# A change to a kernel

A Trainium2 kernel in raw Bass. Each change is traced through the code before it is run; then its result is given, and at the end why.

## The inputs

From the reference program:

~~~python
D_MODEL = 1024
BATCH = 1
SEQ = 512
DEPTH = 1
CTX_LEN = 256
GRID_W = 64
EPS = 1e-6
MIX_WIDTH = D_MODEL
GLA_WIDTH = MIX_WIDTH // 2
DIFF_WIDTH = MIX_WIDTH - GLA_WIDTH
GLA_HEADS = 4
GLA_DV = GLA_WIDTH // GLA_HEADS
GLA_DK = GLA_DV // 2
GLA_QK = GLA_HEADS * GLA_DK
GLA_GATE_RANK = 16
GLA_GATE_NORM = 16.0
GLA_CHUNK = 64
DIFF_HEADS = 4
DIFF_DV = DIFF_WIDTH // DIFF_HEADS
DIFF_DH = DIFF_DV // 2
ROPE_BASE = 10000.0
ROPE_AXIS_DIM = DIFF_DH // 2
Q_BLOCK = 128
FFN_HIDDEN = ((8 * D_MODEL // 3 + 255) // 256) * 256
IN_SIZES = (GLA_QK, GLA_QK, GLA_WIDTH, GLA_WIDTH, 2 * GLA_GATE_RANK, DIFF_WIDTH, DIFF_WIDTH, DIFF_WIDTH)
W_IN_COLS = sum(IN_SIZES)
POOL_WINDOWS = (2, 4, 8, 16)
N_POOL_GROUPS = len(POOL_WINDOWS)
POOL_GROUP_DIM = D_MODEL // 8
POOL_W = N_POOL_GROUPS * POOL_GROUP_DIM
FOX_HEADS = 8
FOX_HEAD_DIM = 64
FOX_W = FOX_HEADS * FOX_HEAD_DIM
OFF_POOL = 0
OFF_Q = OFF_POOL + POOL_W
OFF_K = OFF_Q + FOX_W
OFF_V = OFF_K + FOX_W
OFF_F = OFF_V + FOX_W
def setup_inputs(seed=0):
    out = dict(first_inputs(seed))
    for name, value in second_inputs(seed + 1).items():
        if name != "x":
            out[name + "_2"] = value
    return out
def setup_inputs(seed=0):
    import zlib
    import numpy as np
    out = dict(_drawn_inputs(seed))
    spreads = {}
    factors = {'b_mod': 3.4,
     'norm1_g': 7.922,
     'gla_gate_bias': 7.413,
     'gla_norm_g': 8.0,
     'diff_q_norm_g': 8.0,
     'diff_k_norm_g': 8.0,
     'diff_lambda_q': 7.992,
     'diff_lambda_k': 7.442,
     'diff_norm_g': 64.0,
     'norm2_g': 7.656,
     'conv_b_2': 64.0,
     'mix_pre_g_2': 8.0,
     'mix_post_g_2': 8.0,
     'b_forget_2': 4.08,
     'pool_scale_2': 8.0,
     'w_fox_br_2': 2.722,
     'xa_pre_g_2': 8.0,
     'xa_post_g_2': 26.093,
     'mem_g_2': 8.0,
     'ffn_pre_g_2': 8.0,
     'ffn_post_g_2': 28.455}
    for name, (base, spread) in spreads.items():
        noise = np.random.default_rng([zlib.crc32(name.encode()), seed]).standard_normal(out[name].shape)
        drawn = base * np.exp(spread * noise) if base else spread * noise
        out[name] = __import__('jax').numpy.asarray(drawn.astype(out[name].dtype))
    for name, factor in factors.items():
        out[name] = (out[name] * factor).astype(out[name].dtype)
    return out
~~~

## The kernel

This version passes the check below. Parts that the changes do not touch are left out, as marked.

~~~python
import itertools
import math
from collections import namedtuple
from contextlib import ExitStack
import numpy as np
import concourse.bass as bass
from concourse import mybir
F32 = mybir.dt.float32
F32R = mybir.dt.float32r
U8 = mybir.dt.uint8
ALU = mybir.AluOpType
ACT = mybir.ActivationFunctionType
AX = mybir.AxisListType
D = 1024
S = 512
# ... lines 16 to 26 left out
        ("b_forget_2", 1), ("lam_q", 2), ("lam_k", 2)]
VCOL = {}
_at = 0
for _n, _c in VECS:
# ... lines 31 to 37 stand in the diff
        plan.append((key, w, c0, cn, k0, nk, raw))
    def mt(key, w, c0, nk, cn=128):
        for k0 in range(0, nk, 8):
            add(key + (k0,), w, c0, cn, k0, min(8, nk - k0))
    def tok(key, w, c0):
        for k0 in range(0, 8, 2):
            add(key + (k0,), w, c0, 512, k0, 2)
    tok(("gv",), "w_in", 512)
    mt(("gd",), "w_in", 1536, 8, 32)
    for i in range(2):
        mt(("gk", i), "w_in", 256 + 128 * i, 8)
    tok(("dv",), "w_in", 2592)
    for i in range(4):
        mt(("dk", i), "w_in", 2080 + 128 * i, 8)
    for i in range(2):
        mt(("gq", i), "w_in", 128 * i, 8)
    for i in range(4):
        mt(("gr", i), "w_in", 1024 + 128 * i, 8)
    for i in range(4):
        mt(("dq", i), "w_in", 1568 + 128 * i, 8)
    for m in range(8):
        mt(("wo", m), "w_out", 128 * m, 8)
    for half in range(2):
        if half == 0:
            tok(("f1w",), "w_ffn_in", (0, FF))
        for j in range(11 * half + (0 if half else 2), 11 * half + 11):
            mt(("f1g", j), "w_ffn_in", 128 * j, 8)
            mt(("f1u", j), "w_ffn_in", FF + 128 * j, 8)
# ... lines 66 to 70 left out
    for i in range(4):
        mt(("zq", i), "w_in_2", 512 + 128 * i, 8)
        mt(("zk", i), "w_in_2", 1024 + 128 * i, 8)
    for i in range(4):
        mt(("zu", i), "w_in_2", 128 * i, 8)
    for m in range(8):
        mt(("gp", m), "w_in_2", 2056 + 128 * m, 8)
        if m == 0:
            add(("pw",), "pool_w_2", 0, 128, 0, 4)
        mt(("pb", m), "w_pool_br_2", 128 * m, 4)
    for m in range(8):
        mt(("gf", m), "w_in_2", 3080 + 128 * m, 8)
    for m in range(8):
        mt(("fb", m), "w_fox_br_2", 128 * m, 4)
    for m in range(8):
        mt(("mo", m), "w_mix_out_2", 128 * m, 8)
    for m in range(4):
        mt(("mk", m), "w_xkv_2", 128 * m, 8)
    tok(("mv",), "w_xkv_2", 512)
    tok(("xq",), "w_xq_2", 0)
    for m in range(8):
        mt(("xo", m), "w_xo_2", 128 * m, 4)
    for half in range(2):
        if half == 0:
            tok(("f2w",), "w_up_2", (0, FF))
        for j in range(11 * half + (0 if half else 2), 11 * half + 11):
            mt(("f2g", j), "w_up_2", 128 * j, 8)
            mt(("f2u", j), "w_up_2", FF + 128 * j, 8)
# ... lines 99 to 106 stand in the diff
        self.e = e
        self.met = {}
    def wait_ge(self, sem, value):
        if value > self.met.get(id(sem), 0):
            self.met[id(sem)] = value
            self.e.wait_ge(sem, value)
Sems = namedtuple("Sems", [
    "cc", "vec", "cm", "x", "const", "out",
    "hi", "lo_v", "lo_g", "used",
    "act", "dve",
# ... lines 117 to 123 stand in the diff
    "hnq", "hnt", "hnc", "hns", "hng", "hnv", "hno",
    "lsub", "lexp", "lmul", "lp", "lat", "hop", "hosq", "hov", "mg", "rsilu",
    "kqh", "kql", "fqh", "fql", "cbp", "cbs", "sc", "mx", "ng", "ex", "drec", "dnl", "dw", "fst", "pwv", "pwg",
    "tp", "ta", "pv", "dev", "dsq", "dft", "dfh", "dfl", "mixh", "mixl", "ofh", "ofl",
# ... lines 128 to 131 left out
class Order:
    def __init__(self, names):
        self.value = {n: i + 1 for i, n in enumerate(names)}
    def __getitem__(self, name):
        return self.value[name]
JOBS = (["ctx", "x"] + [f"dk{i}{p}" for i in range(4) for p in "xc"] + ["h0", "h1", "dq0", "dq1", "dq2", "dq3",
        "h2", "h3", "d0", "d1", "d2", "d3", "norm2", "mixpre", "mem", "mixpost", "xapre", "xapost", "ffnpre", "ffnpost"])
def build(nc, ap, out):
# ... lines 140 to 146 stand in the diff
            return ctx.enter_context(nc.semaphore(name))
        def place(name, shape, dt, at):
            with ExitStack() as own:
                own.enter_context(nc.sbuf_tensor(name + "_at", [128, at // 4], F32))
                return own.enter_context(nc.sbuf_tensor(name, [128] + list(shape), dt))
# ... lines 152 to 160 left out
        ident = fix("ident", [128])
        ones = fix("ones", [128])
        bones = fix("bones", [128])
# ... lines 164 to 169 left out
        gup = fix("gup", [512])
        modv = fix("modv", [48, 2])
        gsv = fix("gsv", [4, 8])
        small = fix("small", [64])
# ... lines 174 to 178 left out
        R = [fix(f"R{i}", [512]) for i in range(2)]
# ... lines 180 to 188 left out
        def work(name, shape, dt, kb):
            assert kb * KB + int(np.prod(shape)) * 4 <= WN, (name, kb, WN / KB)
            return place(name, shape, dt, W0 + int(kb * KB))
        def over_x(name, shape, kb):
            return place(name, shape, F32, XT0 + kb * KB)
        def bank(b, n=512, c=0):
            return pall[:, 512 * b + c:512 * b + c + n]
        def v(name, i=0, n=1):
            c = VCOL[name][0] + i
            return vec[:, c:c + n]
        def f(a):
            return a.bitcast(F32)
        def win(a):
# ... lines 202 to 215 stand in the diff
        hch = work("hch", [8, 256], F32R, 32)
        hcl = work("hcl", [8, 256], F32R, 40)
        Kd = work("Kd", [4, 768], F32, 48)
        Vd = work("Vd", [6, 512], F32, 60)
# ... lines 220 to 230 left out
        S_ = work("S_", [2, 2, 4, 128], F32, 40)
# ... lines 232 to 236 left out
        AT = work("AT", [2, 512], F32, 122)
        Kh = [work(f"Kh{i}", [768], F32R, a) for i, a in enumerate((94, 72))]
        Kl = [work(f"Kl{i}", [768], F32R, a + 3) for i, a in enumerate((94, 72))]
        Qh = [work(f"Qh{i}", [512], F32R, a + 6) for i, a in enumerate((94, 72))]
        Ql = [work(f"Ql{i}", [512], F32R, a + 8) for i, a in enumerate((94, 72))]
# ... lines 242 to 244 left out
        PT = [work(f"PT{i}", [6, 128], F32, a) for i, a in enumerate((88, 91, 44))]
        acc = work("acc", [512], F32, 124)
# ... lines 247 to 268 left out
        cb = [work(f"cb{i}", [512], F32, 118 + 2 * i) for i in range(2)] + [R[1], tmp[3]]
# ... lines 270 to 291 left out
        MT = [work(f"MT{i}", [2, 128], F32, 20 + i) for i in range(3)]
        h5h = work("h5h", [8, 512], F32R, 0)
        h5l = work("h5l", [8, 512], F32R, 16)
        ch = work("ch", [11, 512], F32R, 32)
        cl = work("cl", [11, 512], F32R, 54)
# ... lines 297 to 303 stand in the diff
        offs = [0]
        for (_, _, _, cn, _, nk, _) in plan:
            offs.append(offs[-1] + 128 * cn * nk)
        on_pool = {1, 2} | set(range(J[("dk", 2, 0)], J[("wo", 0, 0)] + 1))
        lo_count = [sum((i in on_pool) == (j in on_pool) for i in range(j + 1)) for j in range(len(plan))]
        def lo_done(j):
            return (s.lo_g if j in on_pool else s.lo_v), lo_count[j]
        def cols(j):
            return plan[j][3] * plan[j][5]
        NORMS = ([("A", i) for i in range(16)] + [("n2", i) for i in range(8)] + [("mixpre", i) for i in range(8)]
                 + [("mem", i) for i in range(8)] + [("xapre", i) for i in range(8)] + [("ffnpre", i) for i in range(8)])
        nt_at = Order(NORMS)
        by_pool = {(n, i) for n in ("mixpre", "xapre", "ffnpre") for i in range(1, 8, 2)}
        ml_at = Order([n for n in NORMS if n not in by_pool])
# ... lines 318 to 326 stand in the diff
                 ("gk", 1, 0): (15, 18), ("dv", 0): (18, 21), ("dv", 2): (21, 24), ("dv", 4): (24, 27),
                 ("dv", 6): (27, 32)}
        fills = []
        for half in range(2):
# ... lines 331 to 337 left out
        at = {n: i % 8 for i, n in enumerate(fills)}
# ... lines 339 to 342 left out
        for i, n in enumerate(p[:2] for p in parts if p[2] == 0):
# ... lines 344 to 348 left out
        at |= {n: i % 8 for i, n in enumerate(fills)}
        fills = [("xo", m) for m in range(8)] + ["xapost", "ffnpre"]
        for half in range(2):
# ... lines 352 to 356 left out
        at |= {n: i % 8 for i, n in enumerate(fills)}
# ... lines 358 to 376 left out
        def _(e):
            w = Waits(e)
            def load(j):
                if j >= 4:
                    w.wait_ge(*lo_done(j - 4))
                src = ap["weights"][offs[j]:offs[j + 1]].rearrange("(p n) -> p n", p=128)
                e.dma_start(raw[j % 4][:, 0:cols(j)], src).then_inc(s_raw[j % 4], 16)
# ... lines 384 to 390 stand in the diff
                if n == 8:
                    e.dma_start(xT[:, :, :], ap["x"]).then_inc(s.x, 16)
                if n == 12:
# ... lines 394 to 396 left out
            for dst, name in consts:
                e.dma_start(dst, ap[name]).then_inc(s.const, 16)
            for j in range(4, NU):
# ... lines 400 to 405 left out
        def _(e):
            w = Waits(e)
            a = itertools.count(1).__next__
            table = ["silu"]
            made = [0]
            def use_exp():
                if table[0] != "exp":
                    e.preload_act_table_set("natural_log_exp_and_others")
                    table[0] = "exp"
            def hi(upto):
                for j in range(made[0], min(upto + 1, NU)):
# ... lines 417 to 422 left out
            def root(name, m, n, dim):
# ... lines 424 to 426 left out
                w.wait_ge(s.p_sum, k)
                e.activation(r, m, ACT.Ln, bias=eps, scale=1.0 / dim).then_inc(s.act, 1)
# ... lines 429 to 433 left out
            def square_of(g, k, x):
                if k == 0:
                    e.activation(acc[:, :], x, ACT.Square).then_inc(s.sqa, 1)
                    return
# ... lines 438 to 451 stand in the diff
                elif q >= 4:
                    w.wait_ge(s.sqs, adds(q - 4))
                dst = tmp[q % 4] if q % 8 else first
                e.activation(dst[:, 0:n], src[:, q % 8, :], ACT.Square).then_inc(s.sq, 1)
            w.wait_ge(s.g_const, 1)
# ... lines 457 to 462 stand in the diff
                w.wait_ge(s.mt, nt_at["A", i])
                e.activation(dst, tmp[i % 4][:, 0:n], ACT.Identity, bias=modv[:, k, ctx_:ctx_ + 1]).then_inc(s.mh, 1)
                if i in (1, 3, 7):
                    hi(i // 3)
            def load_mods(i0, i1):
                for i in range(i0, min(i1, 32)):
                    w.wait_ge(s.md, i - 3)
                    e.dma_start(mraw[i % 4][:, :], ap["wmod"][16 + i]).then_inc(s_m[4 + i % 4], 16)
            def gate(i):
# ... lines 472 to 474 left out
                e.activation(G1[:, :], bank(2, 768), ACT.Identity, bias=v("gla_gate_bias", 2 * z + hp)).then_inc(s.g1, 1)
# ... lines 476 to 481 left out
                e.activation(G2[:, :], G2[:, :], ACT.Ln, bias=1.0).then_inc(s.gl, 1)
            w.wait_ge(s.mt, nt_at["A", 14])
# ... lines 484 to 494 left out
            e.activation(small[:, 4:6], bank(6, 2), ACT.Exp).then_inc(s.lam_a, 1)
# ... lines 496 to 510 left out
            w.wait_ge(s.g_const, 3)
# ... lines 512 to 526 left out
            def key_squares(i):
                b = 2 * (i % 2)
                used(("dk", i, 0))
                if i:
                    w.wait_ge(s.p_sum, job[f"dk{i - 1}x"])
                e.activation(tmp[0][:, :], bank(b), ACT.Square).then_inc(s.hnq, 1)
                if i:
                    w.wait_ge(s.p_sum, job[f"dk{i - 1}c"])
# ... lines 535 to 588 left out
            def query_square(i):
                used(("dq", i, 0))
                w.wait_ge(s.p_sum, job[f"dq{i - 1}" if i else "dk3x"])
# ... lines 592 to 612 left out
            e.activation(rS[:, :, :], rS[:, :, :], ACT.Silu).then_inc(s.rsilu, 1)
# ... lines 614 to 712 left out
            def split_norm(name, h_, bias=None):
                for k in range(8):
                    w.wait_ge(s.mt, nt_at[name, k])
                    if bias is None:
                        e.activation(h_[:, k, :], tmp[k % 4][:, :], ACT.Copy).then_inc(s.mh, 1)
                    else:
                        e.activation(h_[:, k, :], tmp[k % 4][:, :], ACT.Identity, bias=bias(k)).then_inc(s.mh, 1)
            split_norm("n2", h2h, lambda k: modv[:, 24 + k, 0:1])
            for half in range(2):
                for jj in range(11 * half, 11 * half + 11):
# ... lines 723 to 732 left out
                    e.activation(tmp[jj % 2][:, :], ffn_bank("f1w", ("f1g", "f1u"), 0, jj), ACT.Silu).then_inc(s.sil, 1)
# ... lines 734 to 759 left out
            e.activation(tmp[0][0:8, :], bank(at["zf"])[0:8, :], ACT.Identity, bias=v("b_forget_2")[0:8, :]).then_inc(s.zfb, 1)
# ... lines 761 to 766 left out
            e.activation(tmp[1][0:8, :], tmp[1][0:8, :], ACT.Ln, bias=1.0).then_inc(s.zfl, 1)
# ... lines 768 to 805 left out
            def fox_sums(h):
# ... lines 807 to 811 left out
                e.activation(cb[h % 4][:, :], bank(4 if h == 1 else 5), ACT.Copy).then_inc(s.cbs, 1)
# ... lines 813 to 825 left out
            for t in range(18):
# ... lines 827 to 831 left out
                if t < 16:
                    for i in (2 * t, 2 * t + 1):
# ... lines 834 to 838 left out
                        e.activation(p, p, ACT.Exp, bias=sd[:, c + 1:c + 2], accum_out=sd[:, c + 2:c + 3]).then_inc(s.ex, 1)
# ... lines 840 to 867 left out
            def mem_part(i):
                w.wait_ge(s.mt, nt_at["mem", i])
# ... lines 870 to 900 left out
            for k in range(8):
                w.wait_ge(s.mt, nt_at["xapre", k])
# ... lines 903 to 936 left out
            def conv(i, b, col):
# ... lines 938 to 941 left out
                e.activation(tmp[i % 4][:, :], b, ACT.Identity, bias=v("conv_b_2", col), scale=v("conv_w_2", 88 + col)).then_inc(s.ca, 1)
# ... lines 943 to 977 left out
        def _(e):
# ... lines 979 to 991 left out
            def newton(name, m, n, dim):
# ... lines 993 to 995 left out
                e.scalar_tensor_tensor(W[:, 0:n], m, EPS * dim, W[:, 0:n], ALU.add, ALU.mult).then_inc(s.rsum, 1)
# ... lines 997 to 1001 left out
            def add_square(g, k):
                if 1 <= k <= 6:
                    w.wait_ge(s.sqa, 8 * g + k + 1)
                    w.wait_ge(s.sqadd, 6 * g + k - 1)
                    e.tensor_tensor(acc[:, :], acc[:, :], tmp[(k - 1) % 3][:, :], ALU.add).then_inc(s.sqadd, 1)
            for q in range(16):
                if q % 8:
                    n, sum_ = (256, acc_c) if q < 8 else (512, acc)
                    w.wait_ge(s.sq, q + 1)
                    w.wait_ge(s.sqs, adds(q) - 1)
                    e.tensor_tensor(sum_[:, 0:n], sum_[:, 0:n], tmp[q % 4][:, 0:n], ALU.add).then_inc(s.sqs, 1)
# ... lines 1013 to 1023 stand in the diff
                                           ALU.mult).then_inc(s.dve, 1)
                d()
                w.wait_ge(s.dve, d())
            def first_norm(i):
# ... lines 1028 to 1030 left out
                w.wait_ge(s.p_sum, job["x"])
                e.scalar_tensor_tensor(tmp[i % 4][:, 0:n], (cmT if c else xT)[:, k, :], gsv[:, c, k:k + 1],
                                       inv("ctx" if c else "x", n), ALU.mult, ALU.mult).then_inc(s.mt, 1)
            def first_rest(i):
# ... lines 1035 to 1037 left out
                e.scalar_tensor_tensor((hcl if c else hxl)[:, k, :], tmp[i % 4][:, 0:n], modv[:, k, c:c + 1],
                                       f((hch if c else hxh)[:, k, :]), ALU.add, ALU.subtract).then_inc(s.ml, 1)
# ... lines 1040 to 1049 left out
            w.wait_ge(s.cb, 3)
            def dots2(key):
                for i in range(*DOTS2[key]):
                    w.wait_ge(s_m[4 + i % 4], 16 * (i // 4 + 2))
                    r = mraw[i % 4][:, :]
                    e.tensor_tensor_reduce(r, r, cbx[:, :], 1.0, 0.0, ALU.mult, ALU.add,
                                           accum_out=modv[:, 16 + i, 0:1]).then_inc(s.md, 1)
            def gate(i):
# ... lines 1058 to 1062 left out
                e.scalar_tensor_tensor(G2[:, :], G2[:, :], -0.0625, G1[:, :], ALU.mult, ALU.add).then_inc(s.dve, 1)
                w.wait_ge(s.dve, d())
                last = win(Fc[:, z, hp, :])[:, :, 127]
                if z == 0:
                    e.tensor_tensor_scan(Fc[:, 0, hp, :], rmask[:, :], G2[:, :], 0.0, ALU.mult, ALU.add).then_inc(s.dve, 1)
                    w.wait_ge(s.dve, d())
                    e.tensor_copy(totb[:, 0, hp, :], last).then_inc(s.tot, 1)
                else:
                    e.tensor_tensor(G1[:, 1:768], G2[:, 0:767], rmask[:, 1:768], ALU.mult).then_inc(s.dve, 1)
# ... lines 1072 to 1074 left out
                    e.tensor_tensor_scan(Fc[:, 1, hp, :], rmask[:, :], G1[:, :], 0.0, ALU.mult, ALU.add).then_inc(s.dve, 1)
                    w.wait_ge(s.dve, d())
                    e.tensor_tensor(totb[:, 1, hp, :], last, win(G2[:, :])[:, :, 127], ALU.add).then_inc(s.tot, 1)
# ... lines 1078 to 1080 left out
            e.tensor_tensor(small[:, 2:4], v("lam_q", 0, 2), v("lam_k", 0, 2), ALU.mult).then_inc(s.lam_v, 1)
            w.wait_ge(s.lam_a, 1)
            e.tensor_tensor(small[:, 6:7], small[:, 5:6], small[:, 4:5], ALU.subtract).then_inc(s.dve, 1)
            w.wait_ge(s.dve, d())
            e.tensor_scalar(small[:, 7:8], small[:, 6:7], -LAM_INIT, None, ALU.add).then_inc(s.lam_v, 1)
# ... lines 1086 to 1092 left out
            def key_gap(hp):
                w.wait_ge(s.md, 32)
# ... lines 1095 to 1128 left out
            def state(i):
# ... lines 1130 to 1135 left out
                for k in range(1, 5):
                    to = own if k == 1 else S_[:, z, hp, order[k + 1], :]
                    frm = own if k <= 2 else S_[:, z, hp, order[k], :]
                    add = bank(6, 128, 128 * k) if k < 4 else bank(7, 128)
                    w.wait_ge(s.stv, 5 * i + k)
                    e.scalar_tensor_tensor(to, frm, dect[:, z, hp, order[k]:order[k] + 1], add, ALU.mult,
                                           ALU.add).then_inc(s.stv, 1)
# ... lines 1143 to 1176 left out
            def level_scores(n):
                hp, lev = n // 8, n % 8
                for sub in range(2):
                    src, dst = win(bank(6 + sub)), win(AT[:, sub, :])
# ... lines 1181 to 1185 left out
                    else:
                        w.wait_ge(s.g_const, 3)
                        w.wait_ge(s.lat, 2 * (n - 1) + sub + 1)
                        m = lmask[:, lev - 1, :].unsqueeze(1).to_broadcast([128, 4, 128])
                        e.copy_predicated(dst, m, src).then_inc(s.lat, 1)
# ... lines 1191 to 1208 left out
            for n in range(16):
# ... lines 1210 to 1213 left out
                if n == 9:
                    out_norm(0)
                    w.wait_ge(s.const, CONST)
                    e.tensor_tensor(modv[:, 16:48, 0], modv[:, 16:48, 0], v("b_mod", 16, 32), ALU.add).then_inc(s.mod2, 1)
                    w.wait_ge(s.mod2, 1)
                    e.scalar_tensor_tensor(gsv[:, 2, :], modv[:, 32:40, 0], 1.0, v("norm2_g", 0, 8), ALU.add,
                                           ALU.mult).then_inc(s.mod2, 1)
# ... lines 1221 to 1259 left out
            for n in range(20):
# ... lines 1261 to 1264 left out
                if 1 <= n <= 16:
# ... lines 1266 to 1270 left out
                    e.scalar_tensor_tensor(e0[:, :], e0[:, :], sd[:, col + 3:col + 4], e1[:, :], ALU.mult,
                                           ALU.add).then_inc(s.dw, 1)
# ... lines 1273 to 1289 left out
            w.wait_ge(s.mod2, 2)
            for m in range(8):
                lo(J[("wo", m, 0)] + 2)
                used(("wo", m, 0))
                e.scalar_tensor_tensor(xT[:, m, :], bank(m % 6), modv[:, 16 + m, 0:1], xT[:, m, :], ALU.mult,
                                       ALU.add).then_inc(s.xw, 1)
# ... lines 1296 to 1298 left out
            def second_norm(k):
# ... lines 1300 to 1302 left out
                e.scalar_tensor_tensor(tmp[k % 4][:, :], xT[:, k, :], gsv[:, 2, k:k + 1], r, ALU.mult, ALU.mult).then_inc(s.mt, 1)
# ... lines 1304 to 1312 left out
            for half in range(2):
# ... lines 1314 to 1327 left out
                for m in range(8):
# ... lines 1329 to 1331 left out
                    e.scalar_tensor_tensor(xT[:, m, :], bank(at["f1d", half, m]), modv[:, 40 + m, 0:1], xT[:, m, :], ALU.mult,
                                           ALU.add).then_inc(s.xw, 1)
                    if half:
                        add_square(1, m)
            def pre_norm(name, gain, h_, l_, units=()):
                for k in range(9):
                    if k < 8:
# ... lines 1339 to 1341 left out
                        e.scalar_tensor_tensor(tmp[k % 4][:, :], xT[:, k, :], v(gain, k), r, ALU.mult, ALU.mult).then_inc(s.mt, 1)
# ... lines 1343 to 1361 left out
            e.tensor_tensor_scan(cT[0:8, :], tmp[0][0:8, :], tmp[0][0:8, :], 0.0, ALU.add, ALU.bypass).then_inc(s.idb, 1)
# ... lines 1363 to 1376 left out
            for i in range(4):
# ... lines 1378 to 1380 left out
                for j in range(i + 1):
# ... lines 1382 to 1384 left out
                    e.tensor_tensor(s_[:, g:512], cur[:, g:512], cur[:, 0:512 - g], ALU.add).then_inc(s.dve, 1)
# ... lines 1386 to 1464 left out
            for m in range(8):
# ... lines 1466 to 1469 left out
                for i in ((), (0,), (1,), (2,), (3,), (4,), (5, 6), (7,))[m]:
# ... lines 1471 to 1474 left out
                    e.scalar_tensor_tensor(t, memT[:, i, :], v("mem_g_2", i), r, ALU.mult, ALU.mult).then_inc(s.mt, 1)
                    w.wait_ge(s.mh, nt_at["mem", i])
                    e.tensor_tensor(MNl[:, i, :], t, f(MNh[:, i, :]), ALU.subtract).then_inc(s.ml, 1)
            def post(g, name, gain, mid=None):
                for k in range(8):
# ... lines 1480 to 1483 left out
                    if k % 3:
                        w.wait_ge(s.yn, post0[g] + k + 1)
                        e.tensor_tensor(xT[:, k, :], xT[:, k, :], y1[:, k, :], ALU.add).then_inc(s.xw, 1)
# ... lines 1487 to 1532 left out
            def conv(i, b, col):
                t = tmp[i % 4][:, :]
                w.wait_ge(s.ca, i + 1)
                e.scalar_tensor_tensor(t[:, 1:512], b[:, 0:511], v("conv_w_2", 44 + col), t[:, 1:512], ALU.mult,
                                       ALU.add).then_inc(s.dve, 1)
                w.wait_ge(s.dve, d())
                e.scalar_tensor_tensor(t[:, 2:512], b[:, 0:510], v("conv_w_2", col), t[:, 2:512], ALU.mult,
                                       ALU.add).then_inc(s.cv, 1)
            for half in range(2):
# ... lines 1542 to 1556 left out
                for m in range(8):
                    lo(J[("f2d", half, m, 8)] + 2)
                    if half:
                        used(("f2d", 1, m, 8))
                        w.wait_ge(s.y, 16 + m + 1)
                        e.tensor_tensor(y1[:, m, :], y1[:, m, :], bank(at["f2d", 1, m]), ALU.add).then_inc(s.yn, 1)
# ... lines 1563 to 1566 left out
        def _(e):
# ... lines 1568 to 1572 left out
            e.memset(eps, EPS).then_inc(s.g_const, 1)
            e.memset(ones[:, :], 1.0).then_inc(s.g_const, 1)
# ... lines 1575 to 1577 left out
            e.tensor_copy(lmask[:, :, :], lmf[:, :, :]).then_inc(s.g_const, 1)
            def rotated(i, dst):
# ... lines 1580 to 1583 left out
                e.tensor_tensor(dst, tmp[2][:, :], tmp[3][:, :], ALU.add).then_inc(s.hno, 1)
# ... lines 1585 to 1635 left out
            def add_y(g, y0):
                for k in range(0, 8, 3):
                    w.wait_ge(s.yn, y0 + k + 1)
                    e.tensor_tensor(xT[:, k, :], xT[:, k, :], y1[:, k, :], ALU.add).then_inc(s.xg, 1)
# ... lines 1640 to 1646 left out
            for m in range(8):
                w.wait_ge(s.mr, 8 + m + 1)
                e.tensor_tensor(merged[:, m, :], merged[:, m, :], tmp[m % 2][:, :], ALU.add).then_inc(s.gadd, 1)
# ... lines 1650 to 1660 left out
        def _(e):
            w = Waits(e)
            freed = {b: [] for b in range(8)}
            def fill(b):
                for sem_, value in freed[b]:
                    w.wait_ge(sem_, value)
# ... lines 1667 to 1670 left out
            def gemm(keys, outs, ready, nk=8, between=None):
                k = 0
                for key in keys:
                    j = J[key]
                    a, b = unit(j)
                    for kk in range(plan[j][5]):
                        ready(k)
                        for o_, xh, xl in outs:
                            e.matmul(o_, a[:, kk, :], xh(k), start=(k == 0), stop=False)
                            e.matmul(o_, a[:, kk, :], xl(k), start=False, stop=False)
                            mm = e.matmul(o_, b[:, kk, :], xh(k), start=False, stop=(k == nk - 1))
                        k += 1
                        if kk == plan[j][5] - 1:
                            mm.then_inc(s.used, 1)
                        if between and k == 4:
                            between()
            def wide(name, banks, xh, xl, ready):
                for k in range(8):
# ... lines 1689 to 1691 left out
                    for i, o_ in enumerate(banks):
# ... lines 1693 to 1697 left out
                        mm = e.matmul(bank(o_), b[:, k % 2, c], xh(k), start=False, stop=(k == 7))
                    if k % 2:
                        mm.then_inc(s.used, 1)
            def tokens(name, k, banks, xh, xl, ready):
                j = J[(name, k)]
                a, b = unit(j)
                for kk in range(2):
                    for i, o_ in enumerate(banks):
                        if k + kk == 0:
                            fill(o_)
                        ready(k + kk, i)
                        h_, l_ = xh(k + kk, i), xl(k + kk, i)
                        e.matmul(bank(o_), h_, a[:, kk, :], start=(k + kk == 0), stop=False)
# ... lines 1711 to 1739 stand in the diff
                w.wait_ge(s.ml, ml_at["A", 2 * k + (i > 3)])
            def rows(a, c):
                return lambda k, i: a[:, k, 128 * i:128 * i + 128] if i < 4 else c[:, k, 128 * i - 512:128 * i - 384]
            x_part = (lambda k: hxh[:, k, :], lambda k: hxl[:, k, :])
            c_part = (lambda k: hch[:, k, :], lambda k: hcl[:, k, :])
            def gate(i):
# ... lines 1746 to 1748 left out
                w.wait_ge(s.dn, 1)
                w.wait_ge(s.const, CONST)
                e.matmul(bank(2), gup[0:32, c:c + 128], down[0:32, 0:512], start=True, stop=True)
                e.matmul(bank(3, 256), gup[0:32, c:c + 128], down[0:32, 512:768], start=True, stop=True).then_inc(s.gp, 1)
# ... lines 1753 to 1760 stand in the diff
            fill(6)
            gemm([("gd", 0)], [(bank(6)[0:32, :],) + x_part, (bank(7, 256)[0:32, :],) + c_part], xc_ready)
            freed[6] = freed[7] = [(s.dn, 1)]
            for i in range(2):
# ... lines 1765 to 1772 left out
            for i, b in enumerate((4, 5, 6, 7, 0, 1)):
                freed[b] = [(s.vg, 6 + i + 1)]
            def turn_keys(i):
# ... lines 1776 to 1779 left out
                for k, win_ in enumerate(windows[z][:5]):
                    to = bank(6, 128, 128 * k) if k < 4 else bank(7, 128)
                    t = e.transpose(to, ktd[:, hp, 128 * win_:128 * win_ + 128], ident[:, :])
# ... lines 1783 to 1785 left out
            def key_sums(i):
# ... lines 1787 to 1789 left out
                e.matmul(bank(4), bones[:, :], tmp[0][:, :], start=True, stop=True).then_inc(s.p_sum, 1)
                w.wait_ge(s.hnq, 2 * i + 2)
                e.matmul(bank(5, 256), bones[:, :], tmp[1][:, 0:256], start=True, stop=True).then_inc(s.p_sum, 1)
                freed[4] = [(s.rsum, job[f"dk{i}x"])]
                freed[5] = [(s.rsum, job[f"dk{i}c"])]
            def state(i):
# ... lines 1796 to 1799 left out
                for k, win_ in enumerate(windows[z][:5]):
                    to = bank(6, 128, 128 * k) if k < 4 else bank(7, 128)
                    for sub in range(2):
                        h = 2 * hp + sub
                        mm = e.matmul(to[64 * sub:64 * sub + 64, :], ktok[z][:, k, hp, 64 * sub:64 * sub + 64],
                                      Vg[:, win_, 128 * h:128 * h + 128], start=True, stop=True)
                mm.then_inc(s.up, 1)
# ... lines 1807 to 1826 left out
            def level(n):
# ... lines 1828 to 1837 left out
                for k in range(4):
                    c = slice(128 * k, 128 * k + 128)
                    for sub in range(2):
                        p = slice(64 * sub, 64 * sub + 64)
                        mm = e.matmul(bank(6 + sub, 128, 128 * k), lh[p, c], rh[p, c], start=True, stop=True)
                        if k == 3:
                            mm.then_inc(s.lp, 1)
                for sub in range(2):
                    freed[6 + sub] = [(s.lat, 2 * n + sub + 1)]
            def head_out(h):
# ... lines 1848 to 1854 left out
                for k in range(4):
# ... lines 1856 to 1859 left out
                    mm = e.matmul(to, S_[p, 1, hp, k, :], qin[p, 1, hp, c], start=False, stop=True)
                mm.then_inc(s.hop, 1)
                freed[b] = [(s.hov, h + 1)]
            def sums(name, came, value, mat, src, b):
                fill(b)
                w.wait_ge(came, value)
                e.matmul(bank(b), mat[:, :], src[:, :], start=True, stop=True).then_inc(s.p_sum, 1)
# ... lines 1867 to 1901 left out
            for n in range(21):
# ... lines 1903 to 1913 left out
                if n < 16:
                    i, h, qt = diff_units[n]
                    qs = slice(128 * qt, 128 * qt + 128)
                    for c in (1, 0):
# ... lines 1918 to 1923 left out
                        for c0, c1 in ((0, 512), (512, 768)):
# ... lines 1925 to 1927 left out
                            mm = e.matmul(to, q1, Kh[h % 2][p, c0:c1], start=False, stop=True)
                        mm.then_inc(s.sc, 1)
                        freed[b] = freed[b + 1] = [(s.mx, 2 * n + 2 - c), (s.ex, 2 * n + 2 - c)]
                if 0 <= n - 4 < 16:
# ... lines 1932 to 1938 left out
                    for k in range(6):
                        mm = e.matmul(bank(b)[:, qs], Vd[:, k, 128 * h:128 * h + 128], PT[i % 3][:, k, :],
                                      start=(k == 0), stop=(k == 5))
                    mm.then_inc(s.pv, 1)
# ... lines 1943 to 1951 left out
            def square_sums(g, name, b):
# ... lines 1953 to 1956 left out
                e.matmul(bank(b), ones[:, :], tmp[3][:, :], start=False, stop=True).then_inc(s.p_sum, 1)
# ... lines 1958 to 2000 left out
            for i in range(4):
# ... lines 2002 to 2004 left out
                if i == 0:
# ... lines 2006 to 2008 left out
                    for qt in range(4):
                        mm = e.matmul(bank(b, 8, 8 * qt), cT[0:8, 128 * qt:128 * qt + 128], ident[0:8, 0:8], start=True, stop=True)
                    mm.then_inc(s.cbp, 1)
# ... lines 2012 to 2019 left out
            for i in range(4):
# ... lines 2021 to 2025 left out
                mm = e.matmul(bank(b), wl[:, i, :], plh[:, i, :], start=False, stop=True)
                mm.then_inc(s.used if i == 3 else s.pm, 1)
                freed[b] = [(s.pme, i + 1)]
            def part(g, m, k0):
# ... lines 2030 to 2034 left out
                for k in range(k0, k0 + 4):
# ... lines 2036 to 2039 left out
                    mm = e.matmul(bank(b), c[:, k, :], xh[:, k, :], start=False, stop=(k == nk - 1))
                if k0 + 4 == nk:
                    mm.then_inc(s.used, 1)
# ... lines 2043 to 2076 left out
            def fox_out(t):
# ... lines 2078 to 2083 left out
                for k in range(qt + 1):
                    for sub in range(2):
                        mm = e.matmul(bank(b)[64 * sub:64 * sub + 64, 128 * qt:128 * qt + 128],
                                      Vf[:, k, 64 * (h + sub):64 * (h + sub) + 64], FT[2 * (t % 2) + sub][:, k, :],
                                      start=(k == 0), stop=(k == qt))
                        if k == qt:
                            mm.then_inc(s.pv, 1)
# ... lines 2091 to 2113 left out
            def mem_sums(i0):
# ... lines 2115 to 2117 left out
                for i in (i0, i0 + 1):
                    w.wait_ge(s.sq, 16 + i + 1)
                    mm = e.matmul(bank(b, 256), ones[:, :], mtile[i % 2][:, :], start=(i == 0), stop=(i == 7))
# ... lines 2121 to 2150 left out
            def x_square_sums(g, name, b, mid=None):
                fill(b)
                for k in range(8):
                    w.wait_ge(s.sq, 24 + 8 * g + k + 1)
                    mm = e.matmul(bank(b), ones[:, :], tmp[k % 4][:, :], start=(k == 0), stop=(k == 7))
# ... lines 2156 to 2167 left out
            for n in range(20):
# ... lines 2169 to 2188 left out
                if 0 <= n - 4 < 16:
# ... lines 2190 to 2196 left out
                    for k in range(2):
                        mm = e.matmul(bank(b)[:, qs], Vm[:, k, 128 * h:128 * h + 128], MT[i % 3][:, k, :],
# ... lines 2199 to 2264 left out
def layouts(inp):
# ... lines 2266 to 2281 left out
    gup = np.zeros((32, 512), np.float32)
# ... lines 2283 to 2320 left out
~~~

## The check

Each version is built for the chip and then run in the instruction-level simulator with its race detector on. The run must end, and the outputs must be finite and agree with the reference within bounds. A version can fail by a data race, a semaphore race, a deadlock, NaN or inf, wrong values, a read of memory that it has not written, or a refusal by the build. The simulator fills memory that was never written with NaN and refuses most reads of bytes that still belong to an earlier tile. The race detector takes semaphore waits and drains, with what follows from them, as order. Queue order serves between TensorE's matmuls and transposes, except in the row-tile case below; on another engine it does not order a compute instruction's write after an earlier compute instruction's read, whatever the distance. It also counts as data races, when nothing orders them, two engines on one PSUM bank and 32-partition quadrant, reads included; two matmuls from different row tiles of one tiling mode into one bank and quadrant; and two Pool instructions in which different Q7 cores both read or both write the same 16 partitions, the cores being counted from each operand's start partition. A wait on an engine's compute instruction covers its earlier compute instructions. Most reads of SBUF or PSUM bytes last written under another tensor's name are refused, padding included.

## Change 1, to the kernel above

~~~diff
--- before.py
+++ after.py
@@ -31,7 +31,7 @@
     VCOL[_n] = (_at, _c)
     _at += _c
 NV = _at
-MODS = [8 * j + k for k in range(8) for j in (1, 0)]
+MODS = (2, 0, 3, 1)
 def weight_plan():
     plan = []
     def add(key, w, c0, cn, k0, nk, raw=False):
@@ -99,8 +99,8 @@
         for m in range(8):
             for k0, nk in ((0, 8), (8, 3)):
                 add(("f2d", half, m, k0), "w_down_2", 128 * m, 128, 11 * half + k0, nk)
-    for m in MODS:
-        mt(("mod", m), "w_mod", 128 * m, 8)
+    for c in MODS:
+        tok(("mod", c), "w_mod", 512 * c)
     return plan
 class Waits:
     def __init__(self, e):
@@ -117,7 +117,7 @@
     "p_sum", "root", "rsum", "rstd",
     "sq", "p_sq", "sqa", "sqadd",
     "mt", "mh", "ml", "mlg",
-    "g_const", "p_cb", "cb", "mdp", "mdv", "sqs", "md", "mod2",
+    "g_const", "p_cb", "cb", "mdp", "mdr", "mdt", "mdv", "sqs", "md", "mod2",
     "vg", "dn", "gq", "lam_v", "lam_p", "lam_a",
     "gp", "g1", "gl", "tot", "dec",
     "kds", "kde", "kdm", "kt", "ktk", "up", "stv", "qis", "qie", "qin",
@@ -140,7 +140,7 @@
     ctx = ExitStack()
     plan = weight_plan()
     J = {p[0]: j for j, p in enumerate(plan)}
-    NU = len(plan) - len(MODS)
+    NU = len(plan) - 4 * len(MODS)
     job = Order(JOBS)
     with ctx:
         def sem(name):
@@ -202,14 +202,15 @@
             return a.rearrange("p (w t) -> p w t", t=128)
         eps = small[:, 0:1]
         nlam = small[:, 7:8]
-        crow = work("crow", [2, 1024], F32, 88)
+        crow = work("crow", [1024], F32, 88)
+        mrow = [work(f"mrow{i}", [2, 512], F32, a) for i, a in enumerate((92, 100))]
         cols_c = small[:, 8:24].rearrange("p (k c) -> p k c", c=2)
         acc_c = work("acc_c", [256], F32, 104)
         cbx = work("cbx", [1024], F32, 106)
         lmf = work("lmf", [NLEV, 128], F32, 64)
         rmask = work("rmask", [768], F32, 117)
         cmT = work("cmT", [8, 256], F32, 48)
-        mod1 = [work(f"mod1_{i}", [8, 128], F32, a) for i, a in enumerate(list(range(0, 32, 4)) + [56, 60] + list(range(68, 88, 4)) + [96])]
+        mod1 = [work(f"mod1_{i}", [2, 512], F32, a) for i, a in enumerate(list(range(0, 32, 4)) + [56, 60] + list(range(68, 88, 4)) + [96])]
         mraw = [over_x(f"mraw{i}", [1024], 4 * i) for i in range(4)]
         hxh = work("hxh", [8, 512], F32R, 0)
         hxl = work("hxl", [8, 512], F32R, 16)
@@ -297,7 +298,7 @@
         s = Sems(*[sem("s_" + n) for n in Sems._fields])
         s_raw = [sem(f"s_raw{i}") for i in range(4)]
         s_m = [sem(f"s_m{i}") for i in range(14)]
-        consts = [(ident[:, :], "ident"), (bones[:, :], "bones"), (gup[0:32, :], "gup"), (rmask[:, :], "rmask"),
+        consts = [(bones[:, :], "bones"), (gup[0:32, :], "gup"), (rmask[:, :], "rmask"),
                   (lmf[:, :, :], "lmask"), (cost[:, :], "cost"), (sint[:, :], "sint"), (neg[:, :], "neg"),
                   (pinv[:, :, :], "pinv")]
         CONST = 16 * len(consts)
@@ -318,9 +319,8 @@
         mlg_at = Order([n for n in NORMS if n in by_pool])
         def norm_done(name, i):
             return (s.mlg, mlg_at[name, i]) if (name, i) in by_pool else (s.ml, ml_at[name, i])
-        def psum_mod(m, n=1):
-            a = bank(7 if m % 8 < 4 else 6, 32).rearrange("p (m c) -> p m c", c=2)
-            return a[:, m:m + n, :]
+        def psum_mod(half, t, n=1):
+            return bank(6 if half else 2, 16).rearrange("p (t c) -> p t c", c=2)[:, t:t + n, :]
         def adds(q):
             return 7 * (q // 8) + q % 8
         DOTS2 = {("gv", 2): (0, 3), ("gv", 4): (3, 6), ("gv", 6): (6, 9), ("gd", 0): (9, 12), ("gk", 0, 0): (12, 15),
@@ -384,7 +384,7 @@
             for n in range(16):
                 w.wait_ge(s.mdp, n - 13)
                 j = NU + n
-                src = ap["weights"][offs[j]:offs[j + 1]].rearrange("(p k c) -> p k c", p=128, c=128)
+                src = ap["weights"][offs[j]:offs[j + 1]].rearrange("(p k c) -> p k c", p=128, c=512)
                 e.dma_start(mod1[n][:, :, :], src).then_inc(s_m[n % 14], 16)
                 if n == 5:
                     e.dma_start(cmT[:, :, :], ap["ctx"]).then_inc(s.cm, 16)
@@ -438,14 +438,19 @@
                 if k > 3 and k < 7:
                     w.wait_ge(s.sqadd, 6 * g + k - 3)
                 e.activation(tmp[3 if k == 7 else (k - 1) % 3][:, :], x, ACT.Square).then_inc(s.sqa, 1)
-            e.dma_start(crow[0:1, :, :], ap["cc"]).then_inc(s.cc, 16)
+            e.dma_start(crow[0:2, :], ap["cc"].rearrange("o i k -> (o i) k")).then_inc(s.cc, 16)
+            e.dma_start(ident[:, :], ap["ident"]).then_inc(s.cc, 16)
             e.dma_start(vec[:, :], ap["vec"]).then_inc(s.vec, 16)
             w.wait_ge(s.p_cb, 1)
-            e.activation(small[:, 8:24], bank(6, 16), ACT.Silu).then_inc(s.cb, 1)
-            for j in range(2):
-                w.wait_ge(s.p_cb, 2 + j)
-                e.activation(cbx[:, 512 * j:512 * j + 512], bank(2 + j), ACT.Silu).then_inc(s.cb, 1)
+            e.activation(small[:, 8:24], bank(3, 16), ACT.Silu).then_inc(s.cb, 1)
+            def mod_rows(half):
+                for j in range(2):
+                    w.wait_ge(s.mdp, 8 * half + 4 * j + 4)
+                    b = 6 + j if half else j
+                    e.activation(mrow[half][0:2, j, :], bank(b)[0:2, :], ACT.Copy).then_inc(s.mdr, 1)
             for q in range(16):
+                if q == 8:
+                    mod_rows(0)
                 n, src, first = (256, cmT, acc_c) if q < 8 else (512, xT, acc)
                 if q % 8 == 0:
                     w.wait_ge(*((s.cm, 16) if q == 0 else (s.x, 16)))
@@ -457,6 +462,12 @@
             root("ctx", bank(4, 256), 256, D)
             root("x", bank(5), 512, D)
             for i in range(16):
+                if i == 4:
+                    mod_rows(1)
+                    for j in range(2):
+                        w.wait_ge(s.p_cb, 2 + j)
+                        e.activation(cbx[:, 512 * j:512 * j + 512], bank(j), ACT.Silu).then_inc(s.cb, 1)
+                        table[0] = "silu"
                 k, ctx_ = i // 2, i % 2
                 n = 256 if ctx_ else 512
                 dst = (hch if ctx_ else hxh)[:, k, :]
@@ -1013,11 +1024,11 @@
             newton("ctx", bank(4, 256), 256, D)
             newton("x", bank(5), 512, D)
             def first_mods(k):
-                w.wait_ge(s.mdp, 2 * k + 8)
+                w.wait_ge(s.mdt, k // 4 + 1)
                 w.wait_ge(s.vec, 16)
-                for m in (8 + k, k):
+                for j, m in enumerate((8 + k, k)):
                     bias = v("b_mod", m, 4).unsqueeze(2).to_broadcast([128, 4, 2])
-                    e.tensor_tensor(modv[:, m:m + 4, :], psum_mod(m, 4), bias, ALU.add).then_inc(s.mdv, 1)
+                    e.tensor_tensor(modv[:, m:m + 4, :], psum_mod(k // 4, 4 * j, 4), bias, ALU.add).then_inc(s.mdv, 1)
                 w.wait_ge(s.mdv, k // 2 + 2)
                 for c in range(2):
                     e.scalar_tensor_tensor(gsv[:, c, k:k + 4], modv[:, 8 + k:12 + k, c], 1.0, v("norm1_g", k, 4), ALU.add,
@@ -1711,29 +1722,42 @@
                         e.matmul(bank(o_), h_, b[:, kk, :], start=False, stop=False)
                         mm = e.matmul(bank(o_), l_, a[:, kk, :], start=False, stop=(k + kk == 7))
                 mm.then_inc(s.used, 1)
-            w.wait_ge(s.cc, 16)
-            w.wait_ge(s.g_const, 2)
+            w.wait_ge(s.cc, 32)
             for k in range(8):
-                for i in range(2):
-                    mm = e.matmul(bank(6, 1, 2 * k + i), crow[0:1, i, 128 * k:128 * k + 128], ones[0:1, 0:1], start=True, stop=True)
+                mm = e.transpose(bank(3, 2, 2 * k), crow[0:2, 128 * k:128 * k + 128], ident[0:2, 0:2])
             mm.then_inc(s.p_cb, 1)
+            freed[3] = [(s.cb, 1)]
+            def turn_mods(half):
+                w.wait_ge(s.mdr, 2 * half + 2)
+                for t in range(8):
+                    mm = e.transpose(psum_mod(half, t)[:, 0, :], mrow[half][0:2, t // 4, 128 * (t % 4):128 * (t % 4) + 128],
+                                     ident[0:2, 0:2])
+                mm.then_inc(s.mdt, 1)
+            def first_sums(b, size, value, sum_):
+                w.wait_ge(s.sqs, value)
+                w.wait_ge(s.g_const, 2)
+                e.matmul(bank(b, size), ones[:, :], sum_[:, 0:size], start=True, stop=True).then_inc(s.p_sum, 1)
+            w.wait_ge(s.cb, 1)
+            for n in range(16):
+                if n == 10:
+                    turn_mods(0)
+                    first_sums(4, 256, 7, acc_c)
+                if n == 13:
+                    first_sums(5, 512, 14, acc)
+                b = (0, 1, 6, 7)[n // 4]
+                w.wait_ge(s_m[n % 14], 16 * (n // 14 + 1))
+                for kk in range(2):
+                    k = 2 * (n % 4) + kk
+                    mm = e.matmul(bank(b)[0:2, :], cols_c[:, k, :], mod1[n][:, kk, :], start=(k == 0), stop=(k == 7))
+                mm.then_inc(s.mdp, 1)
             for j in range(2):
-                e.matmul(bank(2 + j), ones[0:1, :], crow[0:1, 0, 512 * j:512 * j + 512], start=True,
-                         stop=True).then_inc(s.p_cb, 1)
-            w.wait_ge(s.cb, 1)
-            for n, m in enumerate(MODS):
-                if n in (9, 13):
-                    b, size, value, sum_ = (4, 256, 7, acc_c) if n == 9 else (5, 512, 14, acc)
-                    w.wait_ge(s.sqs, value)
-                    e.matmul(bank(b, size), ones[:, :], sum_[:, 0:size], start=True, stop=True).then_inc(s.p_sum, 1)
-                w.wait_ge(s_m[n % 14], 16 * (n // 14 + 1))
-                for k in range(8):
-                    mm = e.matmul(psum_mod(m)[:, 0, :], mod1[n][:, k, :], cols_c[:, k, :], start=(k == 0), stop=(k == 7))
-                mm.then_inc(s.mdp, 1)
-            freed[2] = freed[3] = [(s.cb, 3)]
+                w.wait_ge(s.mdr, j + 1)
+                w.wait_ge(s.g_const, 2)
+                e.matmul(bank(j), ones[0:1, :], crow[0:1, 512 * j:512 * j + 512], start=True, stop=True).then_inc(s.p_cb, 1)
+                freed[j] = [(s.cb, 2 + j)]
+            freed[2] = [(s.mdv, 2)]
             freed[4] = [(s.rsum, job["ctx"])]
             freed[5] = [(s.rsum, job["x"])]
-            freed[6] = freed[7] = [(s.mdv, 4)]
             def x_ready(k):
                 w.wait_ge(s.ml, ml_at["A", 2 * k])
             def xc_ready(k, i=5):
@@ -1753,8 +1777,13 @@
                 freed[2] = freed[3] = [(s.g1, i + 1)]
             for k in range(0, 8, 2):
                 tokens("gv", k, range(6), rows(hxh, hch), rows(hxl, hcl), xc_ready)
+                if k == 0:
+                    turn_mods(1)
+                    freed[6] = [(s.mdv, 4)]
+                    freed[7] = [(s.mdr, 4)]
             for b in range(6):
                 freed[b] = [(s.vg, b + 1)]
+            fill(6)
             w.wait_ge(s.lam_v, 1)
             e.matmul(bank(6, 2), ones[:, :], small[:, 2:4], start=True, stop=True).then_inc(s.lam_p, 1)
             freed[6] = [(s.lam_a, 1)]
~~~

### Trace

1. Hunks in order.
 - `MODS = (2, 0, 3, 1)`: four 512-column chunks instead of 16 blocks of 128.
 - Plan: `tok(("mod", c), "w_mod", 512 * c)`, four units per chunk, each two k by 512 columns.
 - Semaphores `mdr`, `mdt` are new. `NU = len(plan) - 4 * len(MODS)`.
 - `crow` becomes `[1024]` at 88; `mrow` is new at 92 and 100; `mod1` becomes `[2, 512]`.
 - `ident` leaves `consts`.
 - `psum_mod` moves to bank 2 (half 0) and bank 6 (half 1).
 - The DMA source view uses `c=512`.
 - ScalarE: DMAs of `crow` and `ident` on `s.cc`, `mod_rows`, and the cbx Silus at `i == 4`.
 - VectorE: `first_mods` waits on `mdt`.
 - TensorE: transposes, swapped operands, new banks 0, 1, 6, 7, new `freed` entries, `turn_mods(1)` inside the gv loop, `fill(6)`.

2. Plan and loads. 4 chunks × 4 = 16 units, so `NU` is unchanged. A unit has 128·512·2 = 131072 elements, equal to the old 128·128·8, so `offs` and the view `(p k c)` with k = 2 agree. n = 0 is chunk 2 with k 0,1; n = 5 is chunk 0 with k 2,3; n = 15 is chunk 1 with k 6,7. TensorE uses `k = 2 * (n % 4) + kk` and bank `(0, 1, 6, 7)[n // 4]`, the same order. The host packing is left out; `tok` units already exist for other weights.

3. Space. `crow` takes 88–92, `mrow0` 92–96, `mod1[15]` 96–100, `mrow1` 100–104, `acc_c` 104–105, `cbx` 106–110. `mod1[14]` is 84–88. These are disjoint.

4. `crow` and `ident`. The source `[1, 2, 1024]` becomes `[2, 1024]`, matching `crow[0:2, :]`. Two DMAs share `s.cc`; could a partial count pass? The only wait is 32, the full total, so no. Other printed readers of `ident` are on TensorE, after that wait. `CONST` is computed from the list's length, so it follows the removal.

5. First transposes. In `[2,128]`, identity `[2,2]`, out `[128,2]` at columns 2k of bank 3, all fp32 in SBUF to PSUM. After eight, columns are (k c), as `cols_c` reads them. Could later first_mm clears hurt? They clear bits and not data, by the Trainium skill's PSUM page, and nothing accumulates here. ScalarE reads bank 3 after `p_cb` 1; `freed[3]` is `cb` 1. TensorE waits `cb` 1 before the first mod matmul.

6. Mod matmuls. Stationary `cols_c[:, k, :]` is [128,2], moving is [128,512], output `bank(b)[0:2, :]`, one full bank. `start` at k = 0 and `stop` at k = 7; each bank's group closes before that bank is used again. `mdp` counts 1..16. `mod_rows(0)` waits 4 and 8, `mod_rows(1)` waits 12 and 16, exactly the ends of banks 0, 1, 6, 7. ScalarE reads a bank only after its last write, so no bank conflict.

7. Column order. `mrow[0]` holds chunk 2 (modulations 8–11), then chunk 0 (0–3). `turn_mods(0)` puts t = 0..7 as (t c) in bank 2. `first_mods(0)` reads t 0–3 for m = 8 and t 4–7 for m = 0: right. Half 1 has chunk 3 (12–15), then chunk 1 (4–7); `first_mods(4)` takes m = 12, then 4: right.

8. Is bank 6 safe for `turn_mods(1)`? It held chunk 3's rows, read by ScalarE; `w.wait_ge(s.mdr, 2 * half + 2)` asks for 4, so all four copies are done. VectorE then reads after `mdt` 2. `freed[6]` is `mdv` 4, and the added `fill(6)` meets it before the lambda matmul writes there. Bank 7 is written by the gd gemm with only `fill(6)` called; TensorE already passed `mdr` 4, which ends bank 7's reads.

9. Banks 0 and 1 for cbx. `mdr` j+1 ends the row copies; the K = 1 matmul reads row 0 of `crow`, the old index i = 0. ScalarE waits `p_cb` 2+j and increments `cb` to 2 and 3; gv's fills of banks 0 and 1 wait on these. Bank 2 waits `mdv` 2. VectorE's `s.cb` 3 before `dots2` still follows the second cbx write.

10. Overwriting `mod1`. `hxh` and `hxl` lie over `mod1[0..7]`. Their writes descend from VectorE's `w.wait_ge(s.p_sum, job["x"])`, the sum issued at n = 13, which covers matmuls n = 0..12. `mod1[13..15]` at 80, 84, 96 lie outside `hxh..hcl` (0–48). `cmT` at 48–56 meets no `mod1`. The loads at n = 14, 15 on `s_m[0]`, `s_m[1]` wait `mdp` 1, 2, after the first wait on that semaphore.

11. Later increments of `s_m[4..7]` by `mraw` loads: could they satisfy TensorE's wait for n = 4..7? The first such loads are not printed; ScalarE's own `load_mods` follows `mod_rows(0)`, where `mdp` 8 has shown those waits passed.

12. Deadlock, early part. ScalarE: squares q 0–7, `mod_rows(0)` (needs n ≤ 7, which wait only on DMA and `cb` 1), squares 8–15. TensorE at n = 10 waits `mdr` 2 and `sqs` 7, at n = 13 `sqs` 14; each comes from work before any dependence on later TensorE work. `adds(15)` = 14 and ctx ends at 7, matching. `g_const` 2 comes from Pool memsets.

13. Deadlock, the norm loop. At `i == 4` ScalarE waits `mdp` 16 and `p_cb` 2, 3, issued by TensorE before gv. gv k = 0 then needs `cb` 3, `mdv` 2 and `ml_at["A", 3]`: VectorE's `first_rest(3)`, whose inputs i = 0..3 ScalarE wrote before i = 4. After that, `turn_mods(1)` allows `first_mods(4)`. So `first_mods(4)` must come after `first_rest(3)` and after the low split of unit 0 on VectorE (unit 0 is not in `on_pool`). Those calls stand in lines 1040 to 1049, left out. The modulations of k = 4 are first needed at i = 8, and `hi(0)`, `hi(1)` come at i = 1 and 3, so an order that works is natural; an early call would hang. This stays open.

14. Activation tables. `root` switches to the exp set; the later Silu is followed by `table[0] = "silu"`, so the next `use_exp` loads again. Copy and Identity are not the concern, being filler in every set.

15. Row tiles. Transposes and K = 1 matmuls all start at partition 0, so no second row tile enters a bank. `first_sums` in banks 4 and 5 keep their `rsum` releases.

16. Weighing. Values, counts, banks and overlays agree. The riskiest new access is `turn_mods(1)` into bank 6, closed by the `mdr` 4 wait; the remaining risk is the unseen place of `first_mods(4)`, which would give a hang. The forecast is a pass.

Verdict before the run: it passes the check (chance of passing: 80 in 100).

### Result

The version passed the check. It also gave the right result on a Trainium2 chip.

## Why change 1 passed

A near version failed with a data race:

~~~text
RaceCondition: Single-core race (core 0)
READ(ones) without proper synchronization with prior op WRITE(ones) which is Pool instruction #6, but this READ is only synchronized with Pool instructions through #4.
Prior Instruction I-5849 :  PL Memset out=[dt.float32@ones_set:[[128, 128], [1, 128]]] mode=Const constant=1065353216  update:S[s_g_const]++1
Current Instruction I-6140 :  PE Matmult wait:S[s_sqs]>=7 out=[dt.float32@pall_set+2048:[[4096, 128], [1, 256]]] in=[dt.float32@acc_c_set:[[256, 128], [1, 256]], dt.float32@ones_set:[[128, 128], [1, 128]]] start_tensor_calc=True stop_tensor_calc=True tile_size=(128, 128) tile_position=(0, 0)  update:S[s_p_sum]++1
~~~

From that version to this one:

~~~diff
--- before.py
+++ after.py
@@ -1736,4 +1736,5 @@
             def first_sums(b, size, value, sum_):
                 w.wait_ge(s.sqs, value)
+                w.wait_ge(s.g_const, 2)
                 e.matmul(bank(b, size), ones[:, :], sum_[:, 0:size], start=True, stop=True).then_inc(s.p_sum, 1)
             w.wait_ge(s.cb, 1)
~~~

The place most easily broken is the first read of `ones` on TensorE. Before the change, `w.wait_ge(s.g_const, 2)` stood ahead of the `crow` matmuls that used `ones[0:1, 0:1]`, and TensorE's queue order carried it to every later read. The change builds the columns with transposes against `ident`, loaded by DMA and covered by `w.wait_ge(s.cc, 32)`, and the old wait goes with the removed block. The first reader of `ones` is now the `ones` matmul in `first_sums`, at n = 10, into bank 4.

The near version had only `w.wait_ge(s.sqs, value)` there. Its message names the pair: Pool's memset of `ones`, instruction #6, and a matmul waiting on `s_sqs` >= 7 and writing 256 columns at fp32 element 2048 of a partition, which is the start of bank 4 (512 × 4). `sqs` counts VectorE's adds of ScalarE's squares, and neither engine has waited for the memset of `ones` there, so the memset is not ordered; the message gives Pool order only through #4.

The added `w.wait_ge(s.g_const, 2)` counts both memsets, `eps` and `ones`. Rule, from the check and the architecture page: engines run independently, and only a semaphore orders one engine's write before another's read. The `first_sums` call at n = 13 and the K = 1 matmuls come later in the TensorE queue.

The trace in hindsight. Step 12 decided the pass where the near version failed, but only in a clause: "`g_const` 2 comes from Pool memsets" serves there as a deadlock check. The trace never followed the removal of the old wait to the first read of `ones`, and step 16 ranked `turn_mods(1)` as riskiest. Steps 6 to 10 close the bank and overlay risks soundly. Step 13 left open the place of `first_mods(4)`, which stands in left-out lines; the pass settles that it does not hang. Step 2 left the host packing unseen; the right values settle it.

To carry over. When a change removes the instruction in front of which a wait stood, find the next read on that engine that relied on the wait and check that a semaphore still orders the write of those bytes before it.
